# A change to a kernel

A Trainium2 kernel in Tile. Each change is traced through the code before it is run; then its result is given, and at the end why.

## The inputs

From the reference program:

~~~python
D_MODEL = 1024
BATCH = 1
SEQ = 256
DEPTH = 2
N_META = 16
HEAD_DIM = 64
A_Q_HEADS = D_MODEL // HEAD_DIM
A_KV_HEADS = A_Q_HEADS // 4
IDX_HEADS = 8
IDX_DIM = 64
B_HEADS = D_MODEL // HEAD_DIM
D_FF = 4 * D_MODEL
BLOCK = 128
TOPK_MAX = 256
ROPE_THETA = 10000.0
EPS = 1e-6
N_A = DEPTH // 2
N_B = DEPTH - N_A
A_Q_W = A_Q_HEADS * HEAD_DIM
A_KV_W = A_KV_HEADS * HEAD_DIM
IDX_Q_W = IDX_HEADS * IDX_DIM
A_SPLITS = (A_Q_W, A_Q_W + A_KV_W, A_Q_W + 2 * A_KV_W,
            A_Q_W + 2 * A_KV_W + IDX_Q_W, A_Q_W + 2 * A_KV_W + IDX_Q_W + IDX_DIM)
A_IN_W = A_SPLITS[-1] + IDX_HEADS
B_W = B_HEADS * HEAD_DIM
KV_IN_W = 2 * B_W + B_HEADS
N_MIXERS = 2
N_CONV_LAYERS = (DEPTH + N_MIXERS - 1) // N_MIXERS
N_ATTN_LAYERS = DEPTH // N_MIXERS
CONV_WIDTH = 3
ATT_HEADS = 8
ATT_HEAD_DIM = D_MODEL // (2 * ATT_HEADS)
Q_BLOCK = 128
PEER_HEADS = 8
PEER_KEYS = 128
PEER_N_EXPERTS = PEER_KEYS * PEER_KEYS
PEER_TOPK = 16
PEER_QK_DIM = 256
PEER_HALF = PEER_QK_DIM // 2
def setup_inputs(seed=0):
    out = dict(first_inputs(seed))
    for name, value in second_inputs(seed + 1).items():
        if name != "x":
            out[name + "_2"] = value
    return out
def setup_inputs(seed=0):
    import zlib
    import numpy as np
    out = dict(_drawn_inputs(seed))
    spreads = {}
    factors = {'a_q_gain': 8.0,
     'a_k_gain': 8.0,
     'kv_norm': 6.09,
     'kv_k_gain': 8.0,
     'b_q_gain': 8.0,
     'attn_subln_g_2': 23.29}
    for name, (base, spread) in spreads.items():
        noise = np.random.default_rng([zlib.crc32(name.encode()), seed]).standard_normal(out[name].shape)
        drawn = base * np.exp(spread * noise) if base else spread * noise
        out[name] = __import__('jax').numpy.asarray(drawn.astype(out[name].dtype))
    for name, factor in factors.items():
        out[name] = (out[name] * factor).astype(out[name].dtype)
    return out
~~~

## The kernel

This version passes the check below. Parts that the changes do not touch are left out, as marked.

~~~python
import math
from contextlib import ExitStack
import numpy as np
from ml_dtypes import bfloat16
import concourse.bass as bass
import concourse.tile as tile
from concourse import mybir
F32 = mybir.dt.float32
F32R = mybir.dt.float32r
BF = mybir.dt.bfloat16
F16 = mybir.dt.float16
U32 = mybir.dt.uint32
# ... lines 13 to 15 left out
AX = mybir.AxisListType
PSUM = bass.MemoryType.PSUM
S = 256
NM = 16
T = S + NM
D = 1024
KT = D // 128
FF = 4 * D
HD = 64
# ... lines 25 to 33 left out
_VCOLS = {}
# ... lines 35 to 54 left out
def _constants():
# ... lines 56 to 83 left out
    one = np.zeros((128, 4, 4), np.float32)
# ... lines 85 to 89 left out
    sel = np.zeros((80, 16), np.float32)
# ... lines 91 to 97 left out
    one = np.ones(8 * S, np.float32)
# ... lines 99 to 144 left out
def arrays(i):
# ... lines 146 to 156 left out
    q, k, v, qi, ki, wi = np.split(w, [1024, 1280, 1536, 2048, 2112], axis=1)
# ... lines 158 to 186 left out
class Weights:
# ... lines 188 to 238 left out
    def prep(self):
# ... lines 240 to 245 left out
        lo = pool.tile([128, 1024], F32R, name="wlo")
        nc.scalar.copy(hi, raw)
        nc.vector.tensor_sub(lo, raw, hi)
        self.parts[self.ready] = hi, lo
        self.ready += 1
        self.load()
    def next(self, ready=3):
        while self.ready < self.used + ready and self.done < len(self.plan) and self.free(self.ready):
            self.prep()
        t = self.parts.pop(self.used)
        self.used += 1
        return t
class Carved:
    def __init__(self, rows):
        self.rows, self.row, self.rings = rows, 0, {}
    def tile(self, shape, dt, name, bufs=1):
        n = math.prod(shape[1:])
        if name not in self.rings:
            bufs *= 2
            r = -(-n // self.rows.shape[2])
            self.rings[name] = [self.rows[:, self.row + i * r:self.row + i * r + r].rearrange("p r t -> p (r t)")
                                for i in range(bufs)]
            self.row += r * bufs
        ring = self.rings[name]
        ring.append(ring.pop(0))
        return ring[-1][:shape[0], :n]
# ... lines 272 to 277 stand in the diff
        self.later = {}
        self.made = []
        self.sg = None
        self.clock = 0
# ... lines 282 to 285 left out
    def drain(self):
        if self.bg is not None:
            for _ in self.bg:
                pass
        self.bg = None
    def pool(self, name, bufs, space=None, stack=None):
        kw = {} if space is None else {"space": space}
        return (stack or self.ctx).enter_context(self.tc.tile_pool(name=name, bufs=bufs, **kw))
    def bank(self, tag="g"):
        ring = self.rings[tag]
        n = ring[0]
        ring.append(ring.pop(0))
        return self.psum.tile([128, 512], F32, name=f"{tag}{n}", tag=f"bank{n}")
# ... lines 299 to 306 left out
    def v(self, name, j=0):
        o, n = _VCOLS[name]
        return self.vec[:, o + j:o + j + 1]
# ... lines 310 to 335 left out
        for _ in range(n):
            next(self.bg, None)
    def project_two(self, x, n0, n):
        nc = self.nc
        zs = [self.bank(), self.bank()]
        ws = [self.w.next(ready=2), self.w.next(ready=1)]
# ... lines 342 to 366 left out
    def setup(self):
# ... lines 368 to 379 left out
        self.nc01 = self.consts.tile([128, 128], BF, name="nc01")
        self.negi = self.consts.tile([128, 128], BF, name="negi")
# ... lines 382 to 385 left out
        self.ident = self.const(self.consts, "ident")
# ... lines 387 to 390 left out
        nc.vector.tensor_scalar(self.negi, self.ident, NEG, None, op0=ALU.mult)
# ... lines 392 to 403 left out
    def prod(self, out, w, x, n0, n, first=True, last=True):
# ... lines 405 to 444 left out
    def head_sums(self, st, m, z, nm=4):
# ... lines 446 to 460 left out
    def out_half(self, x, half, n, add, post=None):
        nc = self.nc
        for c in range(4):
            w = self.w.next()
            zs = [self.bank(), self.bank()]
            for k in range(4):
                kk = 4 * half + k
# ... lines 468 to 482 left out
    def dsa(self, post):
        nc = self.nc
        with ExitStack() as es:
# ... lines 486 to 505 left out
            def make_gains():
                for nme in ("kg", "qg"):
                    for m, b in (("i", self.ident), ("s", ct["swap"])):
# ... lines 509 to 516 left out
            def rope_out(u, w, rows, mi, msw, dst):
                out = self.bank()
                nc.tensor.matmul(out[:, :T], mi[:rows], u[:rows], start=True, stop=False)
                nc.tensor.matmul(out[:, :T], msw[:rows], w[:rows], start=False, stop=True)
                nc.scalar.copy(dst, out[:, :T])
            z0 = self.project_two(x, 0, T)
            ep = p1.tile([128, T], F32, name="ep")
            rb = p1.tile([128, T], F32, name="rb")
            cr = p1.tile([128, T], F32, name="cr")
            sr = p1.tile([128, T], F32, name="sr")
            self.mean_eps(ep, acc)
            self.rsqrt(rb, ep)
# ... lines 529 to 546 stand in the diff
                    nc.tensor.transpose(wp[:, i * 8:i * 8 + 8], wt[64:72, QT[i][0]:QT[i][0] + 128],
                                        self.ident[64:72, 64:72])
                nc.scalar.activation(wi, wp[:, :16], AF.Copy, scale=8 ** -0.5 * 64 ** -0.5)
            for m in range(4):
                z = self.project(x, 0, T)
                if m == 0:
                    u, w = rope(z0, 64, cr, sr)
                    wt = pw.tile([128, T], F32, name="wt", bufs=1)
                    nc.vector.tensor_mul(wt[64:72], z0[64:72, :T], rb[64:72])
# ... lines 556 to 558 left out
                self.at(1 if m else 2, rope_out, u, w, 128, self.ident, ct["swap"], qi[:, m])
            make_gains()
            nm = [p1.tile([128, T], BF, name=f"nm{i}") for i in range(2)]
            def scores(i):
# ... lines 563 to 570 stand in the diff
                        rl = pw.tile([128, T], F32, name="rl", bufs=2)
                        nc.scalar.activation(rl[:, :sk], lg[:, :sk], AF.Relu)
                        wh = wi[:, i * 8 + h + j:i * 8 + h + j + 1]
                        if h + j == 0:
                            nc.vector.tensor_scalar(acc[:, :sk], rl[:, :sk], wh, None, op0=ALU.mult)
                        else:
                            nc.vector.scalar_tensor_tensor(acc[:, :sk], rl[:, :sk], wh, acc[:, :sk],
                                                           op0=ALU.mult, op1=ALU.add)
                    yield
                nc.vector.tensor_add(acc[:, t0:sk], acc[:, t0:sk], ct["cb"])
                for j in range(TOPK // 8):
                    m8 = pw.tile([128, 8], F32, name="m8", bufs=2)
                    nc.vector.max(m8, acc[:, :sk])
                    nc.vector.match_replace(acc[:, :sk], m8, acc[:, :sk], -3e38)
                    if j % 2 == 1:
                        yield
                nc.vector.tensor_scalar(nm[i][:, :sk], acc[:, :sk], -2e38, None, op0=ALU.is_gt)
                nc.vector.tensor_tensor(nm[i][:, t0:sk], nm[i][:, t0:sk], self.nc01, op=ALU.max)
                yield
            kk = p1.tile([128, 2, T], F32, name="kk")
            vv = p1.tile([128, 3, 256], F32, name="vv")
            qq = p1.tile([128, 8, T], F32, name="qq")
            kst = self.bank("st")
            for m in range(2):
                z = self.project(x, 0, T)
                self.head_sums(kst, m, z[:, :T], 2)
                u, w = rope(z, 128, ct["cos"], ct["sin"])
                self.at(1, rope_out, u, w, 128, gains["kgi"], gains["kgs"], kk[:, m])
            rk = p1.tile([8, T], F32, name="rk")
# ... lines 600 to 608 stand in the diff
                yield from scores(0)
                yield from scores(1)
            def values(m):
                z = self.project(x, 0, T)
                vt = pw.tile([128, T], F32, name="vt", bufs=2)
                nc.vector.tensor_mul(vt, z[:, :T], rb)
                def value():
                    b = self.bank()
                    for c, (s0, n) in enumerate(KC):
                        nc.tensor.transpose(b[:n, c * 128:c * 128 + 128], vt[:, s0:s0 + n], self.ident)
                    nc.scalar.copy(vv[:, 0:2, m * 128:m * 128 + 128],
                                   b[:, :256].rearrange("p (c d) -> p c d", c=2))
                    nc.scalar.copy(vv[:16, 2, m * 128:m * 128 + 128], b[:16, 256:384])
                self.at(1, value)
            self.background(both(), 3)
            values(0)
# ... lines 625 to 652 stand in the diff
                r8 = r8s[a]
                b = self.bank()
                for i, (t0, n) in enumerate(QT):
                    nc.tensor.transpose(b[:n, 8 * i:8 * i + 8], r8[:, t0:t0 + n], self.ident[:8, :8])
                nc.scalar.activation(rq[a][:, 0:2], b[:, 0:16].rearrange("p (i h) -> p i h", i=2), AF.Copy,
# ... lines 658 to 665 stand in the diff
                r8s[a] = pw.tile([8, T], F32, name="r8", bufs=2)
                self.head_rsqrt(r8s[a], st, ep[:8])
            def start(a, rate):
                self.drain()
                self.background(attend(a), rate)
            for a in range(2):
                for m in range(4):
                    z = self.project(x, 0, T)
                    if m == 0:
                        st = self.bank("st")
                    self.head_sums(st, m, z[:, :T])
                    u, w = rope(z, 128, ct["cos"], ct["sin"])
                    self.at(1, rope_out, u, w, 128, gains["qgi"], gains["qgs"], qq[:, 4 * a + m])
# ... lines 679 to 682 left out
            self.flush_tails()
            start(1, 5)
            self.advance(8)
            self.out_half((oh, ol), 0, T, self.add_to(0))
# ... lines 687 to 741 stand in the diff
    def spread_sums(self, pw, sms):
        nc = self.nc
        rp = self.bank()
        for rr in range(4):
            for lo in range(2):
                nc.tensor.matmul(rp[lo * 64:lo * 64 + 64, rr * 128:rr * 128 + 128],
                                 sms[lo][:, rr:rr + 1].to_broadcast([128, 64]), self.ident, start=True, stop=True)
        rb = pw.tile([128, 512], F32, name="rbc", bufs=2)
        nc.scalar.copy(rb, rp)
        return rb
    def finish_heads(self, pw, o, rb, oh, ol, m0, t0):
        nc = self.nc
        on = pw.tile([128, 4, 128], F32, name="on", bufs=2)
        for a in range(0, 4, 2):
            m, c = slice(a, a + 2), slice(a * 128, a * 128 + 256)
            d = slice(m0 + a, m0 + a + 2), slice(t0, t0 + 128)
# ... lines 758 to 770 stand in the diff
        nc.vector.tensor_mul(ls[:n], l3, rq[:n, 2, :, None].to_broadcast([n, 8, n]))
        mx = pw.tile([128, 2, 8], F32, name="mmx", bufs=1)
        nc.vector.tensor_reduce(mx[:n, 0], ls[:n], axis=AX.X, op=ALU.max)
        nc.vector.tensor_sub(ls[:n], ls[:n], mx[:n, 0, :, None].to_broadcast([n, 8, n]))
        nc.scalar.activation(ls[:n], ls[:n], AF.Exp)
        nc.vector.tensor_reduce(mx[:n, 1], ls[:n], axis=AX.X, op=ALU.add)
        nc.vector.reciprocal(mx[:n, 1], mx[:n, 1])
        nc.vector.tensor_mul(ls[:n], ls[:n], mx[:n, 1, :, None].to_broadcast([n, 8, n]))
        yield
        tp = self.bank()
        for j in range(8):
            nc.tensor.transpose(tp[:n, j * n:j * n + n], ls[:n, j], self.ident[:n, :n])
        pt = pw.tile([128, 128], F32, name="mpt", bufs=1)
        nc.scalar.copy(pt[:n], tp[:n, :128])
        yield
        o = self.bank()
        for j in range(8):
            r, lo = divmod(j, 2)
            g = 2 * a + lo
            nc.tensor.matmul(o[lo * 64:lo * 64 + 64, r * n:r * n + n], vv[:n, 0, g * 64:g * 64 + 64],
                             pt[:n, j * n:j * n + n], start=True, stop=True)
        o3 = o[:, :64].rearrange("p (m t) -> p m t", m=4)
        nc.scalar.copy(oh[:, 4 * a:4 * a + 4, 0:n], o3)
        nc.vector.tensor_sub(ol[:, 4 * a:4 * a + 4, 0:n], o3, oh[:, 4 * a:4 * a + 4, 0:n])
        yield
    def mlp_input(self, l, n0, n):
        x = self.xtile("xa", n)
        acc = self.first.tile([128, n], F32, name="sqm", tag="sqm")
# ... lines 799 to 802 left out
    def mlp(self, inp, n0, n, post, units):
        nc = self.nc
        x, acc, _ = inp
# ... lines 806 to 843 left out
    def fox(self, inp, post):
        nc = self.nc
        x, xq, acc, _ = inp
        with ExitStack() as es:
# ... lines 848 to 850 left out
            kk = p1.tile([128, 8, T], F32, name="fk")
            qq = p1.tile([128, 8, S], F32, name="fq")
            vv = p1.tile([128, 3, D], F32, name="fv")
            ep = p1.tile([128, T], F32, name="fep")
            rb = p1.tile([128, T], F32, name="frb")
            cp = p1.tile([80, T], BF, name="cp")
            nc.vector.memset(cp, 0.0)
            sel = p1.tile([80, 2, 16], BF, name="sel")
            sl = self.const(p1, "sel", 80)
            nc.vector.tensor_copy(sel[:, 0], sl[:80])
            nc.vector.tensor_scalar(sel[:, 1], sl[:80], -1.0, None, op0=ALU.mult)
            z0 = self.project_two(x, 0, T)
            f, e = (pw.tile([128, T], F32, name="vt", bufs=2)[:16] for _ in range(2))
            c = pw.tile([16, T], F32, name="fr", bufs=2)
            def gates():
                self.mean_eps(ep, acc)
                self.rsqrt(rb, ep)
                nc.vector.tensor_scalar(ep, ep, EPS, None, op0=ALU.mult)
                nc.vector.tensor_mul(f, z0[:16, :T], rb[:16])
                nc.vector.tensor_scalar(f, f, self.v("fb")[:16], None, op0=ALU.add)
                nc.scalar.activation(e, f, AF.Abs)
                nc.scalar.activation(e, e, AF.Exp, scale=-1.0)
                nc.scalar.activation(e, e, AF.Ln, bias=1.0)
                nc.vector.scalar_tensor_tensor(e, f, 0.0, e, op0=ALU.min, op1=ALU.subtract)
                nc.vector.tensor_tensor_scan(c, self.ones[:16, 0:1].to_broadcast([16, T]), e, 0.0, op0=ALU.mult,
                                             op1=ALU.add)
                for j in range(3):
                    nc.vector.tensor_copy(cp[32 * j:32 * j + 16], c)
# ... lines 879 to 886 stand in the diff
            ol = p1.tile([128, KT, S], F32R, name="fol")
            def heads(dst, x, nn, half):
                hst = None
                for m in range(4):
                    z = self.project(x, 0, nn)
                    if hst is None:
                        hst = self.bank("st")
                    nc.scalar.copy(dst[:, 4 * half + m], z[:, :nn])
                    self.head_sums(hst, m, z[:, :nn])
# ... lines 896 to 906 stand in the diff
                nc.vector.scalar_tensor_tensor(q, q, qg, b, op0=ALU.mult, op1=ALU.mult)
            def value(m, vt):
                b = self.bank()
                for i, (s0, w) in enumerate(KC):
# ... lines 911 to 933 stand in the diff
                        h = 2 * (4 * (j // 2) + b) + j % 2
# ... lines 935 to 944 stand in the diff
                r = pw.tile([16, T], F32, name="fr", bufs=2)[:8]
                self.at(2, self.head_rsqrt, r, st, ep[:8])
                for m in range(4):
                    self.at(3 + m // 2, norm_keys, r, m, half)
            def queries(half):
                st = heads(qq, xq, S, half)
                r = pw.tile([16, T], F32, name="fr", bufs=2)[:8, :S]
                self.at(2, self.head_rsqrt, r, st, ep[:8, NM:])
                for m in range(4):
                    self.at(3 + m // 2, norm_queries, r, m, half)
            def values(half):
                for m in range(4):
                    z = self.project(x, 0, T)
                    vt = pw.tile([128, T], F32, name="vt", bufs=2)
                    nc.vector.tensor_mul(vt, z[:, :T], rb)
                    self.at(1, value, 4 * half + m, vt)
            def start(half, rate):
                self.drain()
                self.background(attend(half), rate)
            for half in range(2):
                for part in (keys, queries) if half == 0 else (queries, keys):
                    part(half)
                self.at(4, start, half, 2 if half == 0 else 5)
                values(half)
            self.out_half((oh, ol), 0, S, self.add_to(NM))
# ... lines 970 to 974 left out
    def ada_steps(self, pool, units):
# ... lines 976 to 979 left out
        for n, j in units:
            m = pool.tile([128, 8], F32, name="ada_m", bufs=2)
            for t in range(8):
# ... lines 983 to 985 left out
                self.tc.keep_in_program_order(
                    nc.vector.tensor_tensor_reduce(raw, raw, silu, 1.0, 0.0, op0=ALU.mult, op1=ALU.add,
                                                   accum_out=m[:, t:t + 1]))
            o, _ = _VCOLS["ada_b"]
            bias = self.vec[:, o + 24 * n + 8 * j:o + 24 * n + 8 * j + 8]
# ... lines 991 to 997 left out
    def side(self, gen, rate):
        self.sg, self.srate, self.scredit = gen, rate, 0
    def side_end(self):
        for _ in self.sg or ():
# ... lines 1002 to 1041 left out
        def tile(m):
            xs = self.h[:, m, NM:]
            nc.scalar.activation(xs, xs, AF.Identity, scale=co[:, m:m + 1], bias=co[:, 8 + m:9 + m])
# ... lines 1045 to 1054 left out
    def norm_tiles(self, n, inp=None):
# ... lines 1056 to 1067 left out
        def sums(m):
# ... lines 1069 to 1081 left out
        def products(m, sq):
# ... lines 1083 to 1086 left out
            if inp or m == KT - 1:
                nc.tensor.matmul(b[:, :S], self.ones, xs(m) if inp else st["sum"], start=False, stop=m == KT - 1,
                                 skip_group_check=True)
# ... lines 1090 to 1115 left out
        nc.scalar.activation(y, v, AF.Abs_reciprocal_sqrt, bias=self.eps[:, 0:1])
# ... lines 1117 to 1136 left out
    def right(self, z, d, y):
        nc = self.nc
        ws = self.lnp.tile([128, 2], F32, name="bws", bufs=2)
# ... lines 1140 to 1144 left out
    def begin(self, inp):
# ... lines 1146 to 1154 left out
        for z in zs:
            o = self.lnp.tile([128, S], F32, name="bo", bufs=4)
            u, ws = self.right(z, d, y)
            nc.scalar.activation(o, u, AF.Identity, bias=ws[:, 1:2])
            self.made.append(o)
    def final(self):
# ... lines 1161 to 1164 left out
        for m in range(KT):
            xs = self.h[:, m, NM:]
            self.normal(m, d, y)
            nc.scalar.activation(xs, xs, AF.Identity, scale=self.vec[:, og + m:og + m + 1],
                                 bias=self.vec[:, ob + m:ob + m + 1])
# ... lines 1170 to 1173 left out
    def conv(self, inp):
        nc = self.nc
        x, n, _ = inp
        with ExitStack() as es:
# ... lines 1178 to 1181 left out
            oh = p1.tile([128, KT, S], F32R, name="coh")
            ol = p1.tile([128, KT, S], F32R, name="col")
# ... lines 1184 to 1210 left out
            self.out_half((oh, ol), 1, S, self.norm_tiles(0, inp))
            self.flush()
        return inp
    def diff(self, inp):
        nc = self.nc
        x, n = inp
        with ExitStack() as es:
# ... lines 1218 to 1227 left out
            oh = p1.tile([128, KT, S], F32R, name="doh")
            ol = p1.tile([128, KT, S], F32R, name="dol")
# ... lines 1230 to 1233 left out
            al = []
            for i in range(2):
                t = p1.tile([2, 8, S], BF, name=f"al{i}")
                nc.scalar.dma_start(t.rearrange("p h s -> p (h s)"), self.a["alibi"][2 * i:2 * i + 2])
# ... lines 1238 to 1265 stand in the diff
                    d = pw.tile([128, 2, 128], F32, name="dd", bufs=4)
                    for p in range(2):
                        nc.vector.tensor_scalar(d[:, p], self.ident, sm[:, p:p + 1], None, op0=ALU.mult)
                    dd[i] = d, ps
            def weights(h):
                for i in range(2):
                    d, ps = dd[i]
                    b = self.bank()
                    for c in range(i + 1):
                        for p in range(2):
                            nc.tensor.matmul(b[:, c * 128:c * 128 + 128], ps[:, p, c * 128:c * 128 + 128], d[:, p],
                                             start=p == 0, stop=p == 1)
                    at = ats[h, i] = pw.tile([128, 2, 128], F32, name=f"dat{i}", bufs=2)
                    nc.scalar.copy(at[:, :i + 1].rearrange("p a t -> p (a t)"), b[:, :128 * i + 128])
            def value(h, vt):
                vh = vhs[h] = pw.tile([128, 2, 128], F32, name="dvh", bufs=2)
                b = self.bank()
                for c in range(2):
                    nc.tensor.transpose(b[:, c * 128:c * 128 + 128], vt[:, c * 128:c * 128 + 128], self.ident)
                nc.vector.tensor_copy(vh.rearrange("p c e -> p (c e)"), b[:, :256])
            def values(h):
                o = self.bank("o")
# ... lines 1288 to 1297 left out
            def norm(h, sq):
                g = groups[h]
                n = len(g)
                if h == g[0]:
                    self.sst = self.bank("st")
                st = self.sst
                nc.tensor.matmul(st[:n, :S], sel[:, h - g[0], :n], sq[:, :S], start=h == g[0], stop=h == g[-1])
# ... lines 1305 to 1311 left out
            def normed(h, j, r):
                b = self.bank()
# ... lines 1314 to 1316 left out
                nc.scalar.copy(oh[:, h], y)
                nc.vector.tensor_sub(ol[:, h], y, oh[:, h])
            def key(h):
                q = pw.tile([128, S], F32, name="dq", bufs=3)
                u, ws = early()
                nc.scalar.activation(q, u, AF.Identity, bias=ws[:, 1:2])
                if h == 4:
                    self.residual(n, q)
# ... lines 1325 to 1333 stand in the diff
                vt = pw.tile([128, S], F32, name="dvt", bufs=2)
                u, ws = early()
                nc.scalar.activation(vt, u, AF.Identity, bias=ws[:, 1:2])
                n = 2 if h < 7 else 1
# ... lines 1338 to 1348 left out
            self.out_half((oh, ol), 0, S, self.gated(2))
            self.flush_tails()
            inp = self.xtile("xa"), 3
            self.out_half((oh, ol), 1, S, self.norm_tiles(2, inp))
            self.flush()
        return inp
    def peer_route(self, l, x, n_in, it, jt, g1, g2, pool, u_chunk, picked):
        nc = self.nc
        NT = S // 128
        pw = pool
        sk = pw.tile([128, 2, 128], F32, name="sk", bufs=1)
# ... lines 1360 to 1390 left out
        def choose(t):
            s4 = si[t].rearrange("p (h a) k -> p h a k", a=2)
            ts, pos = tss[t], poss[t]
            mx = pw.tile([128, 8], F32, name="mx", bufs=1)
# ... lines 1395 to 1420 left out
            for half, place in ((0, ra), (1, cb)):
# ... lines 1422 to 1424 left out
                for hh in range(0, 8, 4):
                    oh = pw.tile([128, 4, 16, 16], F16, name="oh", bufs=1)
# ... lines 1427 to 1430 left out
                    nc.vector.tensor_reduce(pick[:, hh * 16:hh * 16 + 64].rearrange("p (h k) -> p h k", h=4), oh,
                                            axis=AX.X, op=ALU.add)
# ... lines 1433 to 1470 left out
    def peer(self, l, inp):
# ... lines 1472 to 1475 left out
        ND, NG = S - G, G // 16
        with ExitStack() as es:
            self.phase(g=4, f=4)
            with ExitStack() as s1:
# ... lines 1480 to 1535 left out
                def token_rows(g):
                    t0 = ND + 16 * g
                    r = gp.tile([128, D], F32, name="row", bufs=NROW)[:16]
                    for half in range(2):
                        b = self.bank("f")
                        for k in range(4):
                            for part in range(2):
                                nc.tensor.matmul(b[:16, k * 128:k * 128 + 128], x[part][:, 4 * half + k, t0:t0 + 16],
                                                 idr, start=k + part == 0, stop=k == 3 and part == 1,
                                                 skip_group_check=True)
# ... lines 1546 to 1553 left out
                def gathered():
# ... lines 1555 to 1561 left out
                            got[n] = t = gp.tile([128, D], F32, name="row", bufs=NROW)
                            nc.gpsimd.indirect_dma_start(out=t[:], out_offset=None, in_=rows[p][:, :],
                                                         in_offset=bass.IndirectOffsetOnAxis(ap=ei[:, g, k:k + 1], axis=0))
                    def total(g):
                        for m in range(KT):
                            nc.tensor.matmul(out[m][:, 2 * ND + 16 * g:2 * ND + 16 * g + 16],
                                             acc[g][:, m * 128:m * 128 + 128], hsel, start=False, stop=False,
                                             skip_group_check=True)
                    for n in range(NROW - 1):
                        fetch(n)
                    for n, (p, g, k) in enumerate(jobs):
                        fetch(n + NROW - 1)
                        t = got.pop(n)
                        if p == 0:
                            pin(nc.vector.tensor_tensor_reduce(t, t, xr[:, g], 1.0, 0.0, op0=ALU.mult, op1=ALU.add,
                                                               accum_out=dots[:, g, k:k + 1]))
# ... lines 1578 to 1764 left out
~~~

## The check

Each version is built for the chip and then run in the instruction-level simulator with its race detector on. The run must end, and the outputs must be finite and agree with the reference within bounds. A version can fail by a data race, a semaphore race, a deadlock, NaN or inf, wrong values, a read of memory that it has not written, or a refusal by the build. The simulator fills memory that was never written with NaN and refuses most reads of bytes that still belong to an earlier tile. Tile gives a tile its slot at its first write; tiles of one tag take their slots in the order in which the code first writes them, while other ready work may be reordered; a deadlock over slots is found when the kernel is built. The race detector takes semaphore waits and drains, with what follows from them, as order. Queue order serves between TensorE's matmuls and transposes, except in the row-tile case below; on another engine it does not order a compute instruction's write after an earlier compute instruction's read, whatever the distance. It also counts as data races, when nothing orders them, two engines on one PSUM bank and 32-partition quadrant, reads included; two matmuls from different row tiles of one tiling mode into one bank and quadrant; and two Pool instructions in which different Q7 cores both read or both write the same 16 partitions, the cores being counted from each operand's start partition. A wait on an engine's compute instruction covers its earlier compute instructions. Most reads of SBUF or PSUM bytes last written under another tensor's name are refused, padding included.

## Change 1, to the kernel above

~~~diff
--- before.py
+++ after.py
@@ -272,6 +272,7 @@
 QT = ((NM, 128), (NM + 128, 128), (0, NM))
 KC = ((0, 128), (128, 128), (256, 16))
 C1 = ((0, 128), (128, 128))
+HALF = (slice(0, 64), slice(64, 128))
 class Kernel:
     def __init__(self, ctx, tc, a, out):
         self.ctx, self.tc, self.nc, self.a, self.out = ctx, tc, tc.nc, a, out
@@ -529,18 +530,14 @@
             nc.vector.tensor_scalar(ep, ep, EPS, None, op0=ALU.mult)
             nc.vector.tensor_mul(cr, ct["cos"], rb)
             nc.vector.tensor_mul(sr, ct["sin"], rb)
-            ki = p1.tile([128, 2, T], F32, name="ki")
-            nc.gpsimd.memset(ki, 0.0)
-            kz = p1.tile([128, 4, T], F32, name="kz")
-            nc.gpsimd.memset(kz, 0.0)
+            ki = p1.tile([128, T], F32, name="ki")
             qi = p1.tile([128, 4, T], F32, name="qi")
             wi = p1.tile([128, 16], F32, name="wi")
             def indexer_keys(u, w):
                 out = self.bank()
                 nc.tensor.matmul(out[:, :T], ct["dup_i"][:64], u[:64], start=True, stop=False)
                 nc.tensor.matmul(out[:, :T], ct["dup_s"][:64], w[:64], start=False, stop=True)
-                for lo in range(2):
-                    nc.scalar.copy(ki[lo * 64:lo * 64 + 64, lo], out[lo * 64:lo * 64 + 64, :T])
+                nc.scalar.copy(ki, out[:, :T])
             def weights(wt):
                 wp = self.bank()
                 for i in range(2):
@@ -563,8 +560,8 @@
                 t0, sk = QT[i][0], QT[i][0] + 128
                 acc = pw.tile([128, T], F32, name="acc", bufs=2)
                 def logit(h):
-                    lg = self.bank()
-                    nc.tensor.matmul(lg[:, :sk], qi[:, h // 2, t0:t0 + 128], ki[:, h % 2, :sk], start=True, stop=True)
+                    lg, r = self.bank(), HALF[h % 2]
+                    nc.tensor.matmul(lg[:, :sk], qi[r, h // 2, t0:t0 + 128], ki[r, :sk], start=True, stop=True)
                     return lg
                 for h in range(0, 8, 2):
                     for j, lg in enumerate((logit(h), logit(h + 1))):
@@ -600,9 +597,7 @@
             def scale_keys():
                 for m in range(2):
                     b = self.spread(m, rk)
-                    for lo in range(2):
-                        r = slice(lo * 64, lo * 64 + 64)
-                        nc.vector.tensor_mul(kz[r, 2 * m + lo], kk[r, m], b[r])
+                    nc.vector.tensor_mul(kk[:, m], kk[:, m], b)
             self.at(2, self.head_rsqrt, rk, kst, ep[:8])
             self.at(3, scale_keys)
             def both():
@@ -625,28 +620,29 @@
             rq = [p1.tile([128, 3, 8], F32, name=f"rq{a}") for a in range(2)]
             oh = p1.tile([128, KT, T], F32R, name="oh")
             ol = p1.tile([128, KT, T], F32R, name="ol")
-            def logits(u, rr, buf):
-                i, g = u
-                a, lo = divmod(g, 2)
+            def logits(pair, rr, bufs):
+                i, a = pair[0][0], pair[0][1] // 2
                 t0, sk = QT[i][0], QT[i][0] + 128
-                mx, sm, ps = buf
-                lg = self.bank()
-                nc.tensor.matmul(lg[:, :sk], qq[:, a * 4 + rr, t0:t0 + 128], kz[:, g, :sk], start=True, stop=False)
-                nc.tensor.matmul(lg[:, :sk], self.negi, nm[i][:, :sk], start=False, stop=True)
-                nc.vector.tensor_reduce(mx[:, rr:rr + 1], lg[:, :sk], axis=AX.X, op=ALU.max)
-                rc = rq[a][:, i, 2 * rr + lo:2 * rr + lo + 1]
-                nc.vector.scalar_tensor_tensor(mx[:, rr:rr + 1], mx[:, rr:rr + 1], -1.0, rc, op0=ALU.mult,
-                                               op1=ALU.mult)
-                nc.scalar.activation(ps[:, rr, :sk], lg[:, :sk], AF.Exp, bias=mx[:, rr:rr + 1], scale=rc,
-                                     accum_out=sm[:, rr:rr + 1])
-                if rr == 3:
-                    nc.vector.reciprocal(sm, sm)
+                lgs = [self.bank() for _ in range(2)]
+                for lg, r in zip(lgs, HALF):
+                    nc.tensor.matmul(lg[:, :sk], qq[r, a * 4 + rr, t0:t0 + 128], kk[r, a, :sk], start=True, stop=False)
+                for lo, (lg, (mx, sm, ps)) in enumerate(zip(lgs, bufs)):
+                    nc.tensor.matmul(lg[:, :sk], self.negi, nm[i][:, :sk], start=False, stop=True)
+                    nc.vector.tensor_reduce(mx[:, rr:rr + 1], lg[:, :sk], axis=AX.X, op=ALU.max)
+                    rc = rq[a][:, i, 2 * rr + lo:2 * rr + lo + 1]
+                    nc.vector.scalar_tensor_tensor(mx[:, rr:rr + 1], mx[:, rr:rr + 1], -1.0, rc, op0=ALU.mult,
+                                                   op1=ALU.mult)
+                    nc.scalar.activation(ps[:, rr, :sk], lg[:, :sk], AF.Exp, bias=mx[:, rr:rr + 1], scale=rc,
+                                         accum_out=sm[:, rr:rr + 1])
+                    if rr == 3:
+                        nc.vector.reciprocal(sm, sm)
             def value_products(c, units, w, nch, o):
                 for (i, g), pt in units:
                     r = slice(g % 2 * 64, g % 2 * 64 + 64)
                     nc.tensor.matmul(o[r], vv[:w, c, g * 64:g * 64 + 64], pt[:w], start=c == 0, stop=c == nch - 1)
-            def finish(u, o, rb):
-                self.finish_heads(pw, o, rb, oh, ol, u[1] // 2 * 4, QT[u[0]][0])
+            def finish(pair, o, rb):
+                i, g = pair[0]
+                self.finish_heads(pw, o, rb, oh, ol, g // 2 * 4, QT[i][0])
             def attend(a):
                 if a:
                     self.setup_lambda(pw)
@@ -658,8 +654,8 @@
                                      scale=HD ** -0.5)
                 nc.scalar.activation(rq[a][:NM, 2], b[:NM, 16:24], AF.Copy, scale=HD ** -0.5)
                 yield
-                meta = self.dsa_meta(pw, a, qq, kz, vv, rq[a], oh, ol)
-                yield from self.attention(pw, [(i, g) for i in range(2) for g in (2 * a, 2 * a + 1)],
+                meta = self.dsa_meta(pw, a, qq, kk, vv, rq[a], oh, ol)
+                yield from self.attention(pw, [((i, 2 * a), (i, 2 * a + 1)) for i in range(2)],
                                           logits, value_products, finish, meta)
             r8s = {}
             def norms(a, st):
@@ -687,55 +683,51 @@
             self.drain()
             self.out_half((oh, ol), 1, T, self.add_to(0), post)
             self.flush()
-    def attention(self, pw, units, logits, value_products, finish, side=None):
-        nc = self.nc
-        sums = {}
+    def attention(self, pw, pairs, logits, value_products, finish, side=None):
+        nc = self.nc
         def bufs():
-            return (pw.tile([128, 4], F32, name="mx", bufs=3), pw.tile([128, 4], F32, name="sm", bufs=4),
-                    pw.tile([128, 4, T], F32, name="ps", bufs=2))
+            return [(pw.tile([128, 4], F32, name="mx", bufs=4), pw.tile([128, 4], F32, name="sm", bufs=4),
+                     pw.tile([128, 4, T], F32, name="ps", bufs=4)) for _ in range(2)]
         buf = bufs()
         for rr in range(4):
-            logits(units[0], rr, buf)
+            logits(pairs[0], rr, buf)
             yield
-        o = None
-        for n, u in enumerate(units):
+        for n, pair in enumerate(pairs):
             cur = buf
-            sums[n] = cur[1]
-            more = n + 1 < len(units)
+            more = n + 1 < len(pairs)
             if more:
                 buf = bufs()
-            if n % 2 == 0:
-                o = self.bank("o")
-            sk = NM + 128 * u[0] + 128
-            nch = 2 + u[0]
-            pts = []
-            for c in range(4):
-                if more:
-                    logits(units[n + 1], c, buf)
+            o = self.bank("o")
+            i = pair[0][0]
+            sk = NM + 128 * i + 128
+            nch = 2 + i
+            pts = [], []
+            for s in range(8):
+                half, c = divmod(s, 4)
+                if more and s % 2 == 0:
+                    logits(pairs[n + 1], s // 2, buf)
                 if c < nch:
                     s0, w = KC[c]
                     w = min(w, sk - s0)
                     b = self.bank()
                     for rr in range(4):
-                        nc.tensor.transpose(b[:w, rr * 128:rr * 128 + 128], cur[2][:, rr, s0:s0 + w], self.ident)
+                        nc.tensor.transpose(b[:w, rr * 128:rr * 128 + 128], cur[half][2][:, rr, s0:s0 + w], self.ident)
                     pt = pw.tile([128, 512], F32, name="pt", bufs=5)
                     if c == 1:
                         nc.vector.tensor_copy(pt[:w], b[:w])
                     else:
                         nc.scalar.copy(pt[:w], b[:w])
-                    pts.append((pt, w))
-                if n % 2 == 1 and c == 1:
-                    rb = self.spread_sums(pw, (sums[n - 1], sums[n]))
-                if n % 2 == 1 and 1 <= c <= nch:
-                    pt, w = pts[c - 1]
-                    value_products(c - 1, ((units[n - 1], first[c - 1][0]), (u, pt)), w, nch, o)
+                    pts[half].append((pt, w))
+                if half == 1 and c == 1:
+                    rb = self.spread_sums(pw, (cur[0][1], cur[1][1]))
+                if half == 1 and 1 <= c <= nch:
+                    w = pts[1][c - 1][1]
+                    value_products(c - 1, [(u, p[c - 1][0]) for u, p in zip(pair, pts)], w, nch, o)
                 yield
-            first = pts
-            if side is not None:
-                next(side, None)
-            if n % 2 == 1:
-                finish(u, o, rb)
-                yield
+                if side is not None and c == 3:
+                    next(side, None)
+            finish(pair, o, rb)
+            yield
         if side is not None:
             for _ in side:
                 yield
@@ -758,13 +750,13 @@
             nc.vector.tensor_mul(on[:, m].rearrange("p a t -> p (a t)"), o[:, c], rb[:, c])
             nc.scalar.copy(oh[:, d[0], d[1]], on[:, m])
             nc.vector.tensor_sub(ol[:, d[0], d[1]], on[:, m], oh[:, d[0], d[1]])
-    def dsa_meta(self, pw, a, qq, kz, vv, rq, oh, ol):
+    def dsa_meta(self, pw, a, qq, kk, vv, rq, oh, ol):
         nc = self.nc
         n = NM
         lg = self.bank()
         for j in range(8):
-            nc.tensor.matmul(lg[:n, j * n:j * n + n], qq[:, 4 * a + j // 2, 0:n], kz[:, 2 * a + j % 2, 0:n],
-                             start=True, stop=False)
+            r = HALF[j % 2]
+            nc.tensor.matmul(lg[:n, j * n:j * n + n], qq[r, 4 * a + j // 2, 0:n], kk[r, a, 0:n], start=True, stop=False)
             nc.tensor.matmul(lg[:n, j * n:j * n + n], self.negi[:n, :n], self.nc01[:n, :n], start=False, stop=True)
         l3 = lg[:n, :128].rearrange("p (j s) -> p j s", j=8)
         ls = pw.tile([128, 8, n], F32, name="mls", bufs=1)
@@ -879,8 +871,6 @@
                     if j < 2:
                         nc.vector.tensor_sub(c, c, cp[32 * j:32 * j + 16])
             self.at(1, gates)
-            kz = p1.tile([128, 16, T], F32, name="fkz")
-            nc.gpsimd.memset(kz, 0.0)
             qg = p1.tile([128, 1], F32, name="qg8")
             nc.vector.tensor_scalar(qg, self.v("bqg"), HD ** -0.5, None, op0=ALU.mult)
             oh = p1.tile([128, KT, S], F32R, name="foh")
@@ -896,11 +886,8 @@
                 return hst
             def norm_keys(r, m, half):
                 b = self.spread(m, r)
-                for lo in range(2):
-                    s = slice(lo * 64, lo * 64 + 64)
-                    mm = 4 * half + m
-                    nc.vector.scalar_tensor_tensor(kz[s, 2 * mm + lo], kk[s, mm], self.v("kvkg")[s], b[s],
-                                                   op0=ALU.mult, op1=ALU.mult)
+                k = kk[:, 4 * half + m]
+                nc.vector.scalar_tensor_tensor(k, k, self.v("kvkg"), b, op0=ALU.mult, op1=ALU.mult)
             def norm_queries(r, m, half):
                 b = self.spread(m, r)
                 q = qq[:, 4 * half + m]
@@ -911,23 +898,25 @@
                     nc.tensor.transpose(b[:w, i * 128:i * 128 + 128], vt[:, s0:s0 + w], self.ident)
                 nc.scalar.copy(vv[:, 0:2, m * 128:m * 128 + 128], b[:, :256].rearrange("p (c d) -> p c d", c=2))
                 nc.scalar.copy(vv[:NM, 2, m * 128:m * 128 + 128], b[:NM, 256:384])
-            def logits(u, b, buf):
-                i, j = u
+            def logits(pair, b, bufs):
+                i, j = pair[0]
                 t0, sk = NM + 128 * i, NM + 128 * i + 128
-                mx, sm, ps = buf
                 m = 4 * (j // 2) + b
-                h = 2 * m + j % 2
-                lg = self.bank()
-                o = lg[:, :sk]
-                nc.tensor.matmul(o, sel[:, 1, h:h + 1].to_broadcast([80, 128]), cp[:, :sk], start=True, stop=False)
-                nc.tensor.matmul(o, cp[:, t0:t0 + 128], sel[:, 0, h:h + 1].to_broadcast([80, sk]),
-                                 start=False, stop=False)
-                nc.tensor.matmul(o, qq[:, m, i * 128:i * 128 + 128], kz[:, h, :sk], start=False, stop=False)
-                nc.tensor.matmul(lg[:, t0:sk], self.negi, self.nc01, start=False, stop=True)
-                nc.vector.tensor_reduce(mx[:, b:b + 1], o, axis=AX.X, op=ALU.max, negate=True)
-                nc.scalar.activation(ps[:, b, :sk], o, AF.Exp, bias=mx[:, b:b + 1], accum_out=sm[:, b:b + 1])
-                if b == 3:
-                    nc.vector.reciprocal(sm, sm)
+                lgs = [self.bank() for _ in range(2)]
+                for lo, lg in enumerate(lgs):
+                    o, h = lg[:, :sk], 2 * m + lo
+                    nc.tensor.matmul(o, sel[:, 1, h:h + 1].to_broadcast([80, 128]), cp[:, :sk], start=True, stop=False)
+                    nc.tensor.matmul(o, cp[:, t0:t0 + 128], sel[:, 0, h:h + 1].to_broadcast([80, sk]),
+                                     start=False, stop=False)
+                for lg, r in zip(lgs, HALF):
+                    nc.tensor.matmul(lg[:, :sk], qq[r, m, i * 128:i * 128 + 128], kk[r, m, :sk], start=False, stop=False)
+                for lg, (mx, sm, ps) in zip(lgs, bufs):
+                    o = lg[:, :sk]
+                    nc.tensor.matmul(lg[:, t0:sk], self.negi, self.nc01, start=False, stop=True)
+                    nc.vector.tensor_reduce(mx[:, b:b + 1], o, axis=AX.X, op=ALU.max, negate=True)
+                    nc.scalar.activation(ps[:, b, :sk], o, AF.Exp, bias=mx[:, b:b + 1], accum_out=sm[:, b:b + 1])
+                    if b == 3:
+                        nc.vector.reciprocal(sm, sm)
             def value_products(c, units, w, nch, o):
                 for b in range(4):
                     for (i, j), pt in units:
@@ -935,10 +924,11 @@
                         nc.tensor.matmul(o[j % 2 * 64:j % 2 * 64 + 64, b * 128:b * 128 + 128],
                                          vv[:w, c, h * 64:h * 64 + 64], pt[:w, b * 128:b * 128 + 128],
                                          start=c == 0 and b == 0, stop=c == nch - 1, skip_group_check=True)
-            def finish(u, o, rb):
-                self.finish_heads(pw, o, rb, oh, ol, u[1] // 2 * 4, u[0] * 128)
+            def finish(pair, o, rb):
+                i, j = pair[0]
+                self.finish_heads(pw, o, rb, oh, ol, j // 2 * 4, i * 128)
             def attend(half):
-                yield from self.attention(pw, [(i, j) for i in range(2) for j in (2 * half, 2 * half + 1)],
+                yield from self.attention(pw, [((i, 2 * half), (i, 2 * half + 1)) for i in range(2)],
                                           logits, value_products, finish)
             def keys(half):
                 st = heads(kk, x, T, half)
@@ -1238,28 +1228,34 @@
                 al.append(t)
             kzs = []
             for i in range(3):
-                t = p1.tile([128, 2, S], F32, name=f"dkz{i}")
-                nc.gpsimd.memset(t, 0.0)
-                kzs.append(t)
+                kzs.append(p1.tile([128, S], F32, name=f"dkz{i}"))
             sel = self.const(p1, "one").rearrange("p (m h) -> p m h", m=4)
             selT = self.const(p1, "oneT", 4)[:4].rearrange("p (m d) -> p m d", m=4)
             dd, ats, vhs = {}, {}, {}
             def logits(h, q, kz):
+                lgs = [self.bank() for _ in range(2)]
                 for i in range(2):
                     sk = 128 * i + 128
-                    lg = self.bank()
-                    l3 = lg.rearrange("p (a s) -> p a s", a=2)
-                    for p in range(2):
-                        nc.tensor.matmul(l3[:, p, :sk], al[0][:, h, i * 128:sk], al[1][:, h, :sk], start=True,
-                                         stop=False)
-                        nc.tensor.matmul(l3[:, p, :sk], q[:, i * 128:sk], kz[:, p, :sk], start=False, stop=False)
-                        nc.tensor.matmul(l3[:, p, i * 128:sk], self.negi, self.nc01, start=False, stop=True)
+                    for lg in lgs:
+                        nc.tensor.matmul(lg[:, i * 128:i * 128 + sk], al[0][:, h, i * 128:sk], al[1][:, h, :sk],
+                                         start=i == 0, stop=False, skip_group_check=True)
+                for i in range(2):
+                    sk = 128 * i + 128
+                    for lg, r in zip(lgs, HALF):
+                        nc.tensor.matmul(lg[:, i * 128:i * 128 + sk], q[r, i * 128:sk], kz[r, :sk], start=False,
+                                         stop=False, skip_group_check=True)
+                for i in range(2):
+                    sk = 128 * i + 128
+                    for lg in lgs:
+                        nc.tensor.matmul(lg[:, 2 * i * 128:i * 128 + sk], self.negi, self.nc01, start=False, stop=True,
+                                         skip_group_check=True)
+                    l3 = [lg[:, i * 128:i * 128 + sk] for lg in lgs]
                     mx = pw.tile([128, 2], F32, name="dmx", bufs=4)
                     sm = pw.tile([128, 2], F32, name="dsm", bufs=4)
                     ps = pw.tile([128, 2, S], F32, name="dps", bufs=4)
-                    nc.vector.tensor_reduce(mx, l3[:, :, :sk], axis=AX.X, op=ALU.max, negate=True)
                     for p in range(2):
-                        nc.scalar.activation(ps[:, p, :sk], l3[:, p, :sk], AF.Exp, bias=mx[:, p:p + 1],
+                        nc.vector.tensor_reduce(mx[:, p:p + 1], l3[p], axis=AX.X, op=ALU.max, negate=True)
+                        nc.scalar.activation(ps[:, p, :sk], l3[p], AF.Exp, bias=mx[:, p:p + 1],
                                              accum_out=sm[:, p:p + 1])
                     nc.vector.reciprocal(sm, sm)
                     nc.vector.tensor_mul(sm[:, 1:2], sm[:, 1:2], lam[:, 3:4])
@@ -1325,9 +1321,7 @@
                 u, ws = early()
                 kz = kzs[h % 3]
                 nc.scalar.activation(ws, ws, AF.Copy, scale=HD ** -0.5)
-                for p in range(2):
-                    r = slice(p * 64, p * 64 + 64)
-                    nc.scalar.activation(kz[r, p], u[r], AF.Identity, scale=HD ** -0.5, bias=ws[r, 1:2])
+                nc.scalar.activation(kz, u, AF.Identity, scale=HD ** -0.5, bias=ws[:, 1:2])
                 self.at(2, logits, h, q, kz)
                 self.at(4, weights, h)
             def val(h):
~~~

### Trace

1. Hunks in order.
- `HALF`: partition slices 0:64 and 64:128.
- `ki` becomes [128, T]; `kz` and two Pool memsets go; one full copy fills `ki`.
- `logit`: K=64 matmul on `HALF[h % 2]`, one `self.bank()` per head.
- `scale_keys`: `kk[:, m]` scaled in place.
- dsa `logits`: a pair of heads, two banks, K=64 products, then the mask matmul.
- `finish`, `attend`: pairs; `dsa_meta` receives `kk`.
- `attention`: tags mx, sm, ps at bufs 4; 8 steps per pair.
- `dsa_meta`: K=64 products on alternating halves into one bank `lg`.
- fox: `fkz` goes, `norm_keys` in place, `logits` per pair on two banks.
- diff: `dkz` [128, S]; two banks, split by p, each holding both i.
- `key`: one activation writes all of `kz`.

2. Indexer. T = 272. `nc.scalar.copy(ki, out[:, :T])` writes all 128 partitions before `logit` reads them. The old `ki[:, lo]` held `out[lo*64:lo*64+64]` with zeros elsewhere, so `qi[r]` against `ki[r]` contracts the same 64 terms. Both operands start on partition 0 or on 64, as a tile position needs. Do the two row tiles meet in a bank? `logit(h)` and `logit(h + 1)` each call `self.bank()`, and the ring rotates: different banks.

3. Removed memsets. They gave the zero padding and a write-after-write wait for the later writers. Each replacement tile is written whole: `ki` by the copy, `kk[:, m]` by `rope_out` or `heads`, `kz` by `nc.scalar.activation(kz, u, ...)`. No reader touches a padded region any more.

4. `scale_keys`. `tensor_mul(kk[:, m], kk[:, m], b)` is an exact in-place op. The old line read `b[r]` beside `kk[r, m]`, so `b` spans 128 partitions; the body of `spread` is left out. Old `kz[r, 2m+lo] = kk[r, m]*b[r]`; with g = 2a+lo the new read `kk[HALF[lo], a]` is that block. The mapping holds, and fox's `kz[s, 2*mm+lo]` maps to `kk[HALF[lo], m]` likewise.

5. dsa `logits`. For pair ((0,0),(0,1)), rr=0: sk = 144; row tile 0 starts bank A, row tile 64 starts bank B, then the K=128 `negi` matmul closes each. For i=1, sk = 272 ≤ 512. Each bank receives one K=64 row tile and one full-array matmul. `rc` uses index 2*rr+lo as before. `lgs = [self.bank() for _ in range(2)]` keeps the two row tiles apart.

6. Slots in `attention`. Two pairs give 4 tiles each of mx, sm, ps per call, against bufs=4; all four may be live. The next call starts after `self.drain()`, so earlier readers precede in program order. Tag pt, bufs=5, last pair, nch=3: s=0,1,2 make pt 1 to 3, s=4 makes pt 4, s=5 makes pt 5 and then `value_products(0)` reads pt 1 and pt 4. s=6 makes pt 6, which needs a slot; pt 1 was released by the products of s=5. s=7 (c=3) makes none and runs `value_products(2)`. No cycle. For nch=2, products run at s=5 and s=6. `logits(pairs[1], s // 2)` at s = 0, 2, 4, 6 covers rr 0 to 3. `side` advances at s=3 and s=7, once per unit as before. Space: ps grows by 2 × 4 × 272 × 4 = 8704 B; dsa drops `kz` 4352 B and half of `ki` 1088 B, net about +3.3 KB; fox drops 17408 B. The pool `pw` and its total are left out, so the sum cannot be formed.

7. `dsa_meta`. One bank: `lg = self.bank()` stands outside the loop. n = 16, so every output is `lg[:16, ...]`, quadrant 0.
- j=0: `qq[0:64, 4a, 0:16]`, `kk[0:64, a, 0:16]`, K=64, row tile at 0, columns 0:16. Then `negi[:16,:16]`, K=16 at row 0, same columns.
- j=1: `qq[64:128, 4a]`, `kk[64:128, a]`, K=64, row tile at 64, columns 16:32.
- j=2: row tile 0 again, columns 32:48; j=7: row tile 64, columns 112:128.

The K=64 matmuls of j=0 and j=1 have the same shape class (K=64, M=16), different row tiles, the same bank and the same quadrant. What orders them? Both are TensorE instructions. Between them stands only another TensorE matmul, the K=16 mask product. No other engine touches `lg` until `tensor_mul(ls[:n], l3, ...)` after the loop. Their inputs `qq` and `kk` come from VectorE and ScalarE work that comes before the j=0 product, so a wait for these inputs cannot cover that product's completion. Disjoint columns do not help: the Trainium skill, "PSUM — Partial Sum Buffer", states that two TensorE writes from different row tiles of one tiling mode into one bank and quadrant raise the collision error, and that software has to synchronise them. The check says queue order does not serve across row tiles. Tile gives two TensorE instructions on one PSUM tile queue order only. Before the change the product was K=128 against padded `kz`, so no second row tile existed. The pair j=0, j=1 is an unordered conflict, and it repeats for each neighbouring j.

8. Is `dsa_meta` reached? `attend(a)` builds `meta` and passes it as `side`; `next(side, None)` runs at s=3 of the first pair and emits the whole j loop up to the first `yield`. It runs for a=0 and a=1. Accumulation there is sound: each `start=True` clears bits only after the prior column group has finished.

9. fox `logits`. Per bank: two K=80 matmuls, one K=64 on `HALF[lo]`, then the K=128 mask. h = 2m+lo equals the old 2m + j%2, since `pair[0]` has even j. Each bank sees one K=64 row tile; `zip(lgs, HALF)` separates them.

10. diff `logits`. Bank p holds i=0 in columns 0:128 and i=1 in 128:384. `start=i == 0` clears the bank's bits once; i=1's alibi matmul lands on clear bits in disjoint columns and overwrites, the idiom the skill's PSUM page gives. The q·k products accumulate. Mask columns: i=0 0:128; i=1 256:384, the diagonal block. Bank p only takes row tile `HALF[p]` in K=64 mode; the K=2 alibi products are of another tiling mode. Engine reads of the bank at i=0 against the i=1 mask write are cross-engine accesses of one tensor, which Tile serialises. Values match the old layout.

11. Weighing. Steps 2 to 6, 9 and 10 close, with the SBUF total unformed, which leaves a small chance of a refusal by the build. Step 7 does not close: alternating K=64 row tiles write one bank and quadrant in `dsa_meta` with only queue order between them, on every schedule, in the first attention block. The forecast is a data race reported on `lg` in `dsa_meta`.

Verdict before the run: it fails with a data race (chance of passing: 10 in 100).

### Result

The version failed with a data race.

~~~text
PsumBankConflict: PSUM bank conflict (core 0): PE WRITE(g4_1106) and the earlier PE WRITE(g4_1106) both use PSUM bank 4, partitions 0-31, and nothing orders them: the earlier instruction is PE instruction #466 and engine PE is only synchronized with PE instructions through #455. PSUM collision: two Tensor Engine matmuls from different row tiles (stationary operands at SBUF partitions 0 and 64, tiling mode 64x32) write the same PSUM bank quadrant (partitions 0-15 and 0-15) without ordering. The PE array runs different row tiles of one tiling mode concurrently; on trn2 this is NRT error 1004 (PSUM_COLLISION) at 4 or more fp32 columns per matmul and silently wrong sums at 1-2 columns.
Prior Instruction I-1107 :  PE Matmult wait:S[Activation_49]>=92 out=[dt.float32@g4_1106_set:[[512, 16], [1, 16]]] in=[dt.float32@kk_419_set:[[544, 64], [1, 16]], dt.float32@qq_421_set:[[2176, 64], [1, 16]]] start_tensor_calc=True stop_tensor_calc=False tile_size=(64, 32) tile_position=(0, 0) 
Current Instruction I-1109 :  PE Matmult out=[dt.float32@g4_1106_set+16:[[512, 16], [1, 16]]] in=[dt.float32@kk_419_set+34816:[[544, 64], [1, 16]], dt.float32@qq_421_set+139264:[[2176, 64], [1, 16]]] start_tensor_calc=True stop_tensor_calc=False tile_size=(64, 32) tile_position=(64, 0) 
~~~

## Trying a fix

Step 7 found this fault: g4_1106 is its `lg`, I-1107 its j=0 product at row tile 0, I-1109 its j=1 product at row tile 64, columns 16:32. Each head parity needs its own bank, as the three `logits` functions already have.

~~~diff
--- before.py
+++ after.py
@@ -754,12 +754,12 @@
         nc = self.nc
         n = NM
-        lg = self.bank()
+        lgs = [self.bank() for _ in range(2)]
         for j in range(8):
-            r = HALF[j % 2]
+            lg, r = lgs[j % 2], HALF[j % 2]
             nc.tensor.matmul(lg[:n, j * n:j * n + n], qq[r, 4 * a + j // 2, 0:n], kk[r, a, 0:n], start=True, stop=False)
             nc.tensor.matmul(lg[:n, j * n:j * n + n], self.negi[:n, :n], self.nc01[:n, :n], start=False, stop=True)
-        l3 = lg[:n, :128].rearrange("p (j s) -> p j s", j=8)
         ls = pw.tile([128, 8, n], F32, name="mls", bufs=1)
-        nc.vector.tensor_mul(ls[:n], l3, rq[:n, 2, :, None].to_broadcast([n, 8, n]))
+        for j in range(8):
+            nc.vector.tensor_scalar(ls[:n, j], lgs[j % 2][:n, j * n:j * n + n], rq[:n, 2, j:j + 1], None, op0=ALU.mult)
         mx = pw.tile([128, 2, 8], F32, name="mmx", bufs=1)
         nc.vector.tensor_reduce(mx[:n, 0], ls[:n], axis=AX.X, op=ALU.max)
~~~

Even heads write one bank from row tile 0 and odd heads another from row tile 64, so no bank sees both K=64 row tiles. The mask products are of another tiling mode. Eight scalings read only written columns and fill `ls` in the old order with the same factors. New risks: one more ring bank per call, which could clash with a bank held by left-out code, and a second fault behind the first. Passing is likely. Chance of passing: 83 in 100.

The patched version passed the check.

The run confirms that with one bank per head parity the collision is gone, and that the build accepts the extra bank and the eight scalings; the patched version was not run on a chip. The patch cures the fault without added order between the row tiles and keeps the K=64 products. It gives up one ring bank per call and replaces one VectorE multiply by eight. The other printed products on `HALF` already keep the halves in separate banks. The sentence before the patch that each head parity needs its own bank is too strict: another quadrant, or a wait on the earlier row tile's completion, would also part them.

## Why change 1 failed

The rule is the Trainium skill's, "PSUM — Partial Sum Buffer": writes from different row tiles of one tiling mode into one bank and quadrant collide, and software must order them. Before the change one bank was safe, because `qq[:, ...]` against zero-padded `kz` used all 128 rows. Whether a chip would raise the error too is open: that page reports error 1004 at 4 or more fp32 columns per matmul, and these write 16, but a mask product of another tiling mode stands between each two of them (not run on a chip).

The trace in hindsight. Step 7 decided it and named the reported pair. Step 4 rested on the left-out body of `spread`, step 6 on the left-out total of `pw`, and steps 2, 5, 9 and 10 on left-out ring lengths for `self.bank()`. Step 8 called the accumulation sound because each `start=True` comes after the prior column group has finished. For neighbouring `j` that leans on queue order, which step 7 and the message deny between the two row tiles. The message comes from the simulator, so the build accepted the space. The patched version differs only in `dsa_meta` and passes, which settles the other closures for the check. The trace named no second fault, and none showed.

To carry over. When zero-padded K=128 matmuls are replaced by K=64 matmuls on partition halves, list for every PSUM bank and quadrant the row tiles that write it. Two row tiles of one tiling mode must not write one bank and quadrant unordered, even at disjoint columns: give them separate banks or quadrants, or make the later one wait for the earlier one's completion.
